# A change to a kernel

A Trainium2 kernel in raw Bass. Each change is traced through the code before it is run; then its result is given, and at the end why.

## The inputs

From the reference program:

~~~python
D_MODEL = 1024
BATCH = 1
SEQ = 256
DEPTH = 2
N_A = DEPTH // 2
N_B = DEPTH - N_A
HEAD_DIM = 64
MIX_WIDTH = D_MODEL
MEM_HEADS = 4
MEM_WIDTH = MEM_HEADS * HEAD_DIM
MEM_LEN = 256
CONV_CH = MIX_WIDTH - MEM_WIDTH
CONV_K = 3
NSA_HEADS = CONV_CH // HEAD_DIM
NSA_KV_GROUPS = 2
NSA_HPG = NSA_HEADS // NSA_KV_GROUPS
N_BRANCH = 3
NSA_Q_WIDTH = NSA_HEADS * HEAD_DIM
NSA_GATE_WIDTH = NSA_HEADS * N_BRANCH
CMP_LEN = 32
CMP_STRIDE = 16
CMP_HIDDEN = 256
SEL_BLOCK = 64
SEL_TOPK = 16
N_LOCAL_SEL = 2
WINDOW = 512
Q_BLOCK = 128
REL_BUCKETS = 32
REL_MAX_DIST = 1024
FF_DIM = 4 * D_MODEL
EPS = 1e-6
NEG = -1e30
FORCE_SCORE = 1e4
DEPTH_2 = 1
CHUNK = 64
NORM_EPS = 1e-6
RWKV_HEAD = 64
RWKV_WIDTH = D_MODEL
RWKV_HEADS = RWKV_WIDTH // RWKV_HEAD
DECAY_LORA = 64
AAA_LORA = 64
GATE_LORA = 128
RWKV_GN_EPS = 64e-5
RWKV_SPLITS = (RWKV_WIDTH, 2 * RWKV_WIDTH, 3 * RWKV_WIDTH, 3 * RWKV_WIDTH + DECAY_LORA, 3 * RWKV_WIDTH + DECAY_LORA + AAA_LORA)
SSD_WIDTH = 2 * D_MODEL
def setup_inputs(seed=0):
    out = dict(first_inputs(seed))
    for name, value in second_inputs(seed + 1).items():
        if name != "x":
            out[name + "_2"] = value
    return out
def setup_inputs(seed=0):
    import zlib
    import numpy as np
    out = dict(_drawn_inputs(seed))
    spreads = {}
    factors = {'b_q_gain': 5.214,
     'k_gain': 3.906,
     'mem_norm': 4.303,
     'mem_q_gain': 8.0,
     'mem_k_gain': 4.683,
     'b_gate_2': 3.558,
     'rwkv_w_decay_2': 4.713,
     'rwkv_k_k_2': 8.729,
     'rwkv_ln_g_2': 5.847,
     'rwkv_ln_b_2': 8.0,
     'ssd_norm_g_2': 3.428,
     'b_router_group_2': 38.469,
     'b_router_expert_2': 42.945,
     'cmp_pos': 2.811,
     'rwkv_r_k_2': 4.353,
     'ffn_norm_g_2': 4.361}
    for name, (base, spread) in spreads.items():
        noise = np.random.default_rng([zlib.crc32(name.encode()), seed]).standard_normal(out[name].shape)
        drawn = base * np.exp(spread * noise) if base else spread * noise
        out[name] = jnp.asarray(drawn.astype(out[name].dtype))
    for name, factor in factors.items():
        out[name] = (out[name] * factor).astype(out[name].dtype)
    return out
~~~

## The kernel

This version passes the check below. Parts that the changes do not touch are left out, as marked.

~~~python
from contextlib import ExitStack, contextmanager
import numpy as np
import concourse.bass as bass
from concourse import mybir
F32 = mybir.dt.float32
F32R = mybir.dt.float32r
BF16 = mybir.dt.bfloat16
I32 = mybir.dt.int32
ALU = mybir.AluOpType
ACT = mybir.ActivationFunctionType
AX = mybir.AxisListType
P = 128
S = 256
NT = S // P
D = 1024
KD = D // P
HD = 64
NEG = -1e30
EPS = 1e-6
# ... lines 20 to 34 left out
LORA = 64
CT = 64
CH = S // CT
R_COLS = 3 * RW + 2 * LORA + P
SW = 2048
SH = SW // HD
SG = 4
# ... lines 42 to 45 left out
NE, NG, EPG, DE = 32, 4, 8, 512
RING = 4
SLOTS = 64
FAR = 1024.0
UC = 512
# ... lines 51 to 88 left out
class Chain:
    def __init__(self, eng, sem):
        self.eng, self.sem, self.n = eng, sem, 0
# ... lines 92 to 94 left out
        self.eng.wait_ge(self.sem, self.n)
def three(pe, dst, left, right, start, stop):
    inside = not (start or stop)
# ... lines 98 to 103 stand in the diff
        self.src = []
        self.need = {}
        self.done = {}
        self.issued = 0
    def count(self):
        loads = [0] * RING
        for n, src in enumerate(self.src):
# ... lines 111 to 113 left out
    def view(self, n):
        _, kc, cols = self.src[n]
        return self.slots[:, n % RING, 0:kc * cols].rearrange("p (k c) -> p k c", k=kc)
# ... lines 117 to 120 left out
        src, kc, cols = self.src[n]
        before = [u for u in range(n - RING, -1, -RING) if self.src[u] is not None][:1]
        assert not before or before[0] < end
        if before and before[0] in self.done:
# ... lines 125 to 127 left out
    def prefetch(self, sp, end, ahead=0):
# ... lines 129 to 132 left out
def program(nc, a, out, at, dumps=()):
    with ExitStack() as ctx:
        seen = {}
        def sb(name, shape, dt=F32, on=None, side=None):
            seen[name] = seen.get(name, 0) + 1
            name = name if seen[name] == 1 else f"{name}_{seen[name]}"
            return (on or ctx).enter_context(nc.sbuf_tensor(name, shape, dt, side=side) if side
                                              else nc.sbuf_tensor(name, shape, dt))
        used, cooling = [], []
        def sem(name):
            used.append(nc.alloc_semaphore(name=f"{name}_{len(seen)}_{len(used)}"))
            return used[-1]
# ... lines 145 to 157 left out
        ps = ctx.enter_context(nc.psum_tensor("ps", [P, 8, 512], F32))
# ... lines 159 to 163 left out
        def c_(name):
            lo, hi = at[name]
            return const[:, lo:hi]
        ident = c_("ident")
# ... lines 168 to 176 left out
        stream = Stream(slots, [ctx.enter_context(nc.semaphore(f"weights_landed_{s}")) for s in range(RING)])
        unit = {}
# ... lines 179 to 186 left out
        def columns(w, c0, c1, rows=D):
# ... lines 188 to 225 left out
        def keep_warm(pe, n, bank=7):
            nought = c_("noughts").bitcast(BF16)
            for _ in range(n):
                pe.matmul(ps[:, bank], nought[:, 0:P], nought[:, 0:UC], start=True, stop=True)
        def stage(name, n_jobs, produce, consume, on_vector=lambda j: j % 2 == 0, uses=(), loads=(), ahead=0):
            full, free_v, free_a = sem(name + "_full"), sem(name + "_free_v"), sem(name + "_free_a")
# ... lines 232 to 236 left out
            with meeting() as block:
# ... lines 238 to 247 left out
                def _(dve):
                    chain = Chain(dve, chain_v)
                    for j in range(n_jobs):
                        if on_vector(j):
                            dve.wait_ge(full, j + 1)
                            consume(dve, j, bank(j), chain, True).then_inc(free_v, 1)
                @block.scalar
                def _(act):
                    chain = Chain(act, chain_a)
                    for j in range(n_jobs):
                        if not on_vector(j):
                            act.wait_ge(full, j + 1)
                            consume(act, j, bank(j), chain, False).then_inc(free_a, 1)
                @block.sync
                def _(sp):
                    for dst, src in loads:
                        sp.dma_start(dst, src).then_inc(loaded, 16)
                    if uses:
                        stream.prefetch(sp, max(dict(uses)) + 1, ahead)
# ... lines 267 to 273 stand in the diff
            followed, next_hi = sem(name + "_followed"), sem(name + "_next_hi")
            half_chunks = KD // 2
            n_banks = 8
# ... lines 277 to 290 left out
            with ExitStack() as on:
# ... lines 292 to 295 left out
                w_split = [sb(f"{name}_w_{part}", [P, depth, half_chunks * UC], F32R, on=on) for part in ("hi", "lo")]
                def piece(n):
# ... lines 298 to 300 left out
                    return raw, [p[:, n % depth, 0:half_chunks * cols].rearrange("p (k c) -> p k c", c=cols)
                                 for p in w_split]
                def steps(n):
# ... lines 304 to 310 stand in the diff
                                split_h(n, s)
                            split_w(n, s)
                    if own:
                        for g in range(depth, len(groups)):
                            split_h(g, slice(0, half_chunks))
                    for n in range(len(units)):
                        for p in (2 * n + depth, 2 * n + 1 + depth):
                            if p < n_pieces:
# ... lines 319 to 324 stand in the diff
                            for j in whole[0][n - 1] if n else ():
                                later(j)
                    if later:
                        for j in whole[0][-1]:
                            later(j)
                with meeting() as block:
# ... lines 331 to 335 left out
                    def _(pe):
                        keep_warm(pe, 8)
                        for n, (u, first_chunk, products) in enumerate(units):
                            for half in range(2):
                                _, w = piece(2 * n + half)
                                for step, (job, kind, c0, width, t, first, last) in \
# ... lines 342 to 347 left out
                                    if half == 0 and first and job >= n_banks:
                                        b = job - n_banks
                                        pe.wait_ge(free_v if on_vector(b) else free_a, nth(b))
                                    for k in range(step.start, step.stop):
# ... lines 352 to 358 left out
                                        else:
                                            mm = three(pe, bank(job)[:, 0:width],
                                                       [p[:, c, t * P:(t + 1) * P] for p in pair], wk,
                                                       start=begin, stop=end)
                                    if last and half == 1:
# ... lines 364 to 369 stand in the diff
                            keep_warm(pe, warm_after, quiet % n_banks)
                    @block.scalar
                    def _(act):
                        chain = Chain(act, chain_a)
                        def split_w(n, s):
                            u = units[n // 2][0]
                            act.wait_ge(stream.sems[u % RING], stream.need[u])
                            if n >= depth:
                                act.wait_ge(*whole[1][n - depth])
                            raw, w = piece(n)
                            act.activation(w[0][:, s, :], raw[:, s, :], ACT.Copy).then_inc(w_hi, 1)
                        def split_h(g, s):
                            c = slice(groups[g] + s.start, groups[g] + s.stop)
                            act.activation(pair[0][:, c, :], src[:, c, :], ACT.Copy).then_inc(h_hi, 1)
                        def empty(j):
                            if not on_vector(j):
                                act.wait_ge(full, j + 1)
                                consume(act, j, bank(j), chain, False).then_inc(free_a, 1)
                            if act_then:
                                act.wait_ge(free_v, nth(j))
                                act_then(act, j).then_inc(followed, 1)
                        def split_next():
                            w, raw, u = early
# ... lines 393 to 399 stand in the diff
                        def split_w(n, s):
                            dve.wait_ge(w_hi, after(n, s))
                            raw, w = piece(n)
                            dve.tensor_tensor(w[1][:, s, :], raw[:, s, :], w[0][:, s, :].bitcast(F32), ALU.subtract)\
                                .then_inc(w_lo, 1)
                        def split_h(g, s):
                            dve.wait_ge(h_hi, after(g, s))
                            c = slice(groups[g] + s.start, groups[g] + s.stop)
                            dve.tensor_tensor(pair[1][:, c, :], src[:, c, :], pair[0][:, c, :].bitcast(F32),
                                              ALU.subtract).then_inc(h_lo, 1)
                        def empty(j):
                            if on_vector(j):
                                dve.wait_ge(full, j + 1)
                                consume(dve, j, bank(j), chain, True).then_inc(free_v, 1)
                        def later(j):
                            dve.wait_ge(followed, j + 1)
                            dve_then(dve, j, chain)
                        def split_next():
                            w, raw, u = early
# ... lines 419 to 425 stand in the diff
                            sp.dma_start(dst, source).then_inc(loaded, 16)
                        for n, (u, _, _) in enumerate(units):
                            stream.done[u] = (w_lo, 2 * (n + 1) + 2)
                        stream.prefetch(sp, units[-1][0] + 1, ahead)
# ... lines 430 to 434 left out
        def token_products(u0, n_units, width=UC):
            return [(u0 + n, 0, [(n * NT + t, "token", 0, width, t, True, True) for t in range(NT)])
                    for n in range(n_units)]
        def copy(eng, vector, dst, src):
            return eng.tensor_copy(dst, src) if vector else eng.activation(dst, src, ACT.Copy)
        def feature_chunk(pe, u, c0, width, dst, src=None):
# ... lines 441 to 444 left out
        def token_tile(pe, u, c0, width, t, dst, src=None, first=True, last=True):
# ... lines 446 to 474 left out
        def col(name, i, n=1):
            tile, r = col_at[name]
            return cols[:, tile, r + i:r + i + n]
# ... lines 478 to 483 left out
        for name, _, n in gain_rows:
# ... lines 485 to 488 left out
        def gain(name, i=0, n=HD):
            lo = g_at[name][0] + i
            return gains[:, lo:lo + n]
        first = ctx.enter_context(ExitStack())
# ... lines 493 to 499 left out
        rows_landed = ctx.enter_context(nc.semaphore("rows_landed"))
# ... lines 501 to 706 left out
        def norm(name, src, outs, scaled=None, sync=None):
# ... lines 708 to 772 left out
            sums, means, roots, scale = (sem(f"{name}_{s}") for s in ("squares", "means", "roots", "scale"))
# ... lines 774 to 807 left out
        def attention(name, items, cat, cT=None):
# ... lines 809 to 819 left out
            with ExitStack() as on:
# ... lines 821 to 840 left out
                with meeting() as block:
# ... lines 842 to 853 left out
                        def turn(i):
                            it = items[i]
                            pe.wait_ge(scaled, i + 1)
                            if i:
                                pe.wait_ge(taken, i)
                            if it["kind"] == "c":
                                src = padded[:, it["t"]].rearrange("p h w -> p (h w)")
                                blocks = NH // 4
                            else:
                                src, blocks = packed(i), 8
                            for b in range(blocks):
                                mm = pe.transpose(turn_banks()[:, b * P:(b + 1) * P], src[:, b * P:(b + 1) * P], ident)
                            mm.then_inc(turned, 1)
# ... lines 867 to 891 left out
                    def _(dve):
                        chain = Chain(dve, chain_sem)
                        def maxima(i):
# ... lines 895 to 914 left out
                            for parity in range(2):
                                for k in range(it["per"] // 2):
                                    lo = k * 2 * it["keys"]
                                    last = dve.tensor_tensor(
# ... lines 919 to 963 left out
                    def _(act):
                        def exps(i):
# ... lines 966 to 974 left out
                            for s in range(2 * it["per"]):
                                lo = s * it["keys"]
# ... lines 977 to 980 left out
                                last = act.activation(packed(i)[:, lo:lo + it["keys"]], src, ACT.Exp,
                                                      bias=segments(top, i)[:, s:s + 1],
                                                      accum_out=segments(sums, i)[:, s:s + 1])
# ... lines 984 to 992 left out
                        def empty(i):
# ... lines 994 to 999 left out
                        for i in range(n + 2):
# ... lines 1001 to 1004 left out
                            if i >= 2:
                                empty(i - 2)
# ... lines 1007 to 1019 stand in the diff
                    mm = pe.transpose(bank[:, t * P:(t + 1) * P], src[:, t, j * P:(j + 1) * P], ident)
                return mm
            def consume(eng, j, bank, chain, vector):
                if scale is None:
# ... lines 1024 to 1028 left out
        def turn_into_pair(name, src, chunks, pair, scale=None):
            turned, led, left = sem(name + "_turned"), sem(name + "_hi"), sem(name + "_lo")
            with meeting() as block:
                @block.tensor
                def _(pe):
                    for c in range(chunks):
                        if c >= 8:
                            pe.wait_ge(left, c - 7)
# ... lines 1037 to 1040 left out
                def _(act):
                    for c in range(chunks):
                        act.wait_ge(turned, c + 1)
                        act.activation(pair[0][:, c, :], ps[:, c % 8, 0:S], ACT.Copy, scale=scale(c) if scale else 1.0)\
                            .then_inc(led, 1)
                @block.vector
                def _(dve):
                    for c in range(chunks):
                        dve.wait_ge(led, c + 1)
                        dve.scalar_tensor_tensor(pair[1][:, c, :], ps[:, c % 8, 0:S], scale(c) if scale else 1.0,
                                                 pair[0][:, c, :].bitcast(F32), ALU.mult, ALU.subtract)\
                            .then_inc(left, 1)
        def close_sums(pe, closed=None):
            nought = c_("noughts").bitcast(BF16)
            for b in range(4, 8):
                mm = pe.matmul(ps[:, b], nought[:, 0:P], nought[:, 0:UC], start=False, stop=True)
# ... lines 1057 to 1063 stand in the diff
            body = 2
            trips = n_units // RING
            pieces = 4
# ... lines 1067 to 1069 left out
            ups, rest, rect, squared, hid_hi, hid_lo, downs, closed, w_hi, w_lo = \
                (sem(f"mlp{layer}_{s}") for s in ("ups", "rest", "summed", "squared", "hid_hi", "hid_lo", "downs",
                                                  "closed", "w_hi", "w_lo"))
            nm = UC // P
            nb = nm // 2
            with ExitStack() as on:
                w_split = [(first, sb("mlp_w_" + part, [P, 2, KD * UC // 2], F32R, on=on))
                           for part, first in zip(("hi", "lo"), w_first)]
# ... lines 1078 to 1083 stand in the diff
                        return buf[0][:, j % SPLIT]
                    return buf[1][:, j % SPLIT - 2, :].rearrange("p (k c) -> p k c", k=2)
                def raw_piece(j):
                    kc = 4 if j % pieces < 2 else 2
                    return stream.view(u0 + j // 2)[:, (j % 2) * kc:(j % 2 + 1) * kc, :]
                def both(buf, b):
                    return buf[:, 2 * b:2 * b + 2, :].rearrange("p m s -> p (m s)")
# ... lines 1091 to 1130 stand in the diff
                        def split(i, j, free=None):
                            jj = j % (body * pieces)
                            u = u0 + jj // 2
# ... lines 1134 to 1138 left out
                            act.activation(piece_slot(w_split[0], jj), raw_piece(jj), ACT.Copy).then_inc(w_hi, 1)
                        def turn(i, b, last=False):
                            for m in range(nb):
                                done = i * (body * nb) + (b * nb + m + 1)
                                act.wait_ge(ups, done)
                                act.activation(rec[:, 2 * m:2 * m + 2, :], ps[:, 2 * m:2 * m + 2, S:], ACT.Copy)\
                                    .then_inc(rest, 1)
                                act.wait_ge(squared, done)
                                act.activation(both(hid[0], m), both(rec, m), ACT.Copy).then_inc(hid_hi, 1)
                            if not last:
                                j = (b + 1) * pieces
                                split(i, j)
                                split(i, j + 1)
# ... lines 1152 to 1159 stand in the diff
                        for b in range(body):
                            turn(trips - 1, b, last=b == body - 1)
                    @block.vector
                    def _(dve):
                        def split(i, j):
                            jj = j % (body * pieces)
                            dve.wait_ge(w_hi, i * (body * pieces) + (j + 1))
                            dve.tensor_tensor(piece_slot(w_split[1], jj), raw_piece(jj),
                                              piece_slot(w_split[0], jj).bitcast(F32), ALU.subtract).then_inc(w_lo, 1)
                        def turn(i, b, last=False):
                            for m in range(nb):
                                done = i * (body * nb) + (b * nb + m + 1)
                                dve.wait_ge(rest, done)
                                dve.tensor_tensor(rec[:, 2 * m:2 * m + 2, :], rec[:, 2 * m:2 * m + 2, :],
                                                  ps[:, 2 * m:2 * m + 2, 0:S], ALU.add).then_inc(rect, 1)
                                dve.wait_ge(rect, done)
                                dve.scalar_tensor_tensor(both(rec, m), both(rec, m), 0.0, both(rec, m), ALU.max, ALU.mult)\
                                    .then_inc(squared, 1)
                                dve.wait_ge(hid_hi, done)
                                dve.tensor_tensor(both(hid[1], m), both(rec, m), both(hid[0], m).bitcast(F32),
                                                  ALU.subtract).then_inc(hid_lo, 1)
                            if not last:
# ... lines 1182 to 1199 stand in the diff
                        with sp.Fori(0, trips - 1) as i:
                            for n in range(RING):
                                sp.wait_ge(w_lo, i * (body * pieces) + 2 * (n + 1))
                                sp.dma_start(stream.view(u0 + n), (up_v, down_v)[n % 2][i + 1, n // 2])\
# ... lines 1204 to 1208 left out
        def conv_layer(kn, first):
            with ExitStack() as on:
                nconv = CONV_CH // P
                cat = sb("cat", [P, KD, S], on=on)
# ... lines 1213 to 1225 left out
                units = [(u0 + n, 0, products[4 * n:4 * n + 4]) for n in range(5)]
# ... lines 1227 to 1242 left out
                def consume(eng, j, bank, chain, vector):
# ... lines 1244 to 1262 left out
                split_stage("a_in", units, consume, hT, on_vector=lambda j: j >= nconv, on_pool=query_roots,
                            ahead=RING - 1, warm_after=20)
                def turn(pe, j, bank):
                    of, pair = divmod(j, MW // P)
                    for t in range(NT):
                        src = (qn[:, t], kn[:, 1, t])[of]
                        mm = pe.transpose(bank[:, t * P:(t + 1) * P], src[:, pair * P:(pair + 1) * P], ident)
                    return mm
                stage("mem_turns", 2 * MW // P, turn, lambda eng, j, bank, chain, vector:
# ... lines 1272 to 1280 stand in the diff
                sq = sb("mq_sq", [P, NT, MW], on=on)
                st = sb("mq_st", [P, 2, NT, MH], on=on)
                head_norm(f"mq{layer}", [([heads(qn)], heads(q), heads(sq), st,
                                          gain("mem_q_gain", layer * HD), HD ** -0.5)], warm=12)
                turn_into(f"mq_turn{layer}", qn, MW // P, qT)
        def memory_item(layer, t, qT, chunk0, empty):
            rows = lambda parity: slice(parity * HD, (parity + 1) * HD)
            return dict(
# ... lines 1289 to 1294 left out
                empty=empty)
# ... lines 1296 to 1308 left out
        def shared_kv(sh, hkv, keys):
            with ExitStack() as on2:
# ... lines 1311 to 1323 left out
                def consume(eng, j, bank, chain, vector):
# ... lines 1325 to 1363 left out
                def turn(pe, j, bank):
                    for k in range(2):
                        mm = pe.transpose(bank[:, k * P:k * P + G * NC], hidden[:, j, k * P:(k + 1) * P],
                                          ident[0:G * NC, 0:G * NC])
                    return mm
# ... lines 1369 to 1386 left out
        def queries_and_keys(sh, keys, q, gates, mq, qT, mqT, dist):
# ... lines 1388 to 1400 left out
            with ExitStack() as on:
# ... lines 1402 to 1411 left out
                with meeting() as block:
# ... lines 1413 to 1508 left out
                    def _(dve):
# ... lines 1510 to 1515 left out
                        def scale(i, g, outs):
# ... lines 1517 to 1521 left out
                            for out_ in outs:
                                last = dve.tensor_tensor(out_, scaled, g.unsqueeze(1).unsqueeze(1).broadcast_to(shape),
# ... lines 1524 to 1548 left out
        def nsa_layer(sh, first, keys, held):
            with ExitStack() as on:
                cat = sb("cat", [P, KD, S], on=on)
# ... lines 1552 to 1574 left out
                for t in range(NT):
# ... lines 1576 to 1578 left out
                    for k0 in range(0, NH // 2, pairs):
# ... lines 1580 to 1594 left out
                        items.append(dict(
# ... lines 1596 to 1599 left out
                            bias=lambda parity, k, k0=k0, t=t, nk=nk:
                                dist[:, 2 * (k0 + k) + parity, falling(255 + t * P, nk)],
                            factors=[by_parity(gates[:, t, 2 * k0:2 * (k0 + pairs), 1:3])],
# ... lines 1603 to 1611 stand in the diff
                v = sb("rw_v", [P, RC, S], on=on)
                r = sb("rw_r", [P, RC, S], on=on)
                k = sb("rw_kraw", [P, RC, S], on=on)
                u0 = unit["rwkv"]
                w_da, w_g = by_a[:, 0, :], by_a[:, 1, :]
                with ExitStack() as on2:
                    shifted = sb("rw_shifted", [P, 2, S + 1], on=on2)
                    raw = lambda j: (r, k, v, lora)[j // RC][:, j % RC, :]
                    def consume(eng, j, bank, chain, vector):
# ... lines 1621 to 1646 left out
                turned, led = sem("ya_turned"), sem("ya_led")
# ... lines 1648 to 1670 left out
        def rwkv_prepare(on, lora, r, k, v, w_da, w_g, qr, bh, kh, kk, carry, bonus, gate):
# ... lines 1672 to 1694 left out
            with meeting() as block:
# ... lines 1696 to 1781 left out
                def _(dve):
# ... lines 1783 to 1809 left out
                    for h in range(2):
# ... lines 1811 to 1813 left out
                        last = dve.tensor_tensor(r_, r_, chunks(r, h), ALU.mult)
# ... lines 1815 to 1833 left out
        def rwkv_chunks(on, v, r, k, gate, bonus, qr, bh, kh, kk, carry):
# ... lines 1835 to 2000 left out
            with meeting() as block:
# ... lines 2002 to 2018 left out
                def _(dve):
                    chain = Chain(dve, work)
                    wide = lambda z: z.unsqueeze(2).broadcast_to([P, RC, HD])
                    def step(n, s, p):
# ... lines 2023 to 2028 left out
                        else:
# ... lines 2030 to 2032 left out
                            last = dve.tensor_tensor(by_head(states[:, (n + 1) % 2, p, :]), by_head(src),
# ... lines 2034 to 2110 left out
                            def unit_products(unit_n):
                                for n in (2 * unit_n, 2 * unit_n + 1):
                                    if n >= 6:
                                        pe.wait_ge(raw_out, 2 * (n - 5))
                                    _, w = piece(n)
                                    for i in range(2):
                                        for k in range(KD):
                                            if n == 0 and i == 0 and k in (0, KD // 2):
                                                pe.wait_ge(h_lo, 1 + k // (KD // 2))
                                                pe.wait_ge(w_lo, 1 + k // (KD // 2))
                                            elif n and i == 0 and k == 0:
                                                pe.wait_ge(w_lo, n + 2)
                                            mm = three(pe, chunk_bank(2 * n + i), [p[:, k, i * P:(i + 1) * P] for p in w],
                                                       [p[:, k, :] for p in h_pair], start=(k == 0), stop=(k == KD - 1))
                                    mm.then_inc(full, 1)
# ... lines 2126 to 2489 left out
        def project(name, u0, src, dst, parts=1, pair=None, depth=3, loads=()):
# ... lines 2491 to 2718 left out
                def view(n):
                    return slot(n).rearrange("p (k c) -> p k c", k=4 if n % 3 == 2 else KD)
# ... lines 2721 to 2841 left out
                        dve.tensor_copy(y_lo[:, :], c_("noughts")).then_inc(y_rest, 1)
                        dve.tensor_copy(spread[:, 1, :], c_("noughts")[:, 0:S]).then_inc(spread_ready, 1)
# ... lines 2844 to 2973 left out
        def final_norm(row, landed):
            with ExitStack() as on:
# ... lines 2976 to 2980 left out
                with meeting() as block:
# ... lines 2982 to 2992 left out
                    def _(dve):
                        dve.scalar_tensor_tensor(sq[:, 1, :], x[:, 1, :], 1.0 / D, x[:, 1, :], ALU.mult, ALU.mult,
                                                 accum_out=st[:, 0, 1:2]).then_inc(sums, 1)
# ... lines 2996 to 3001 left out
                    def _(pool):
                        pool.wait_ge(sums, NT)
# ... lines 3004 to 3014 stand in the diff
            with ExitStack() as opened:
                opening(sb("mem", [P, NT, D], on=opened), sb("rows", [P, 3, P], on=opened),
# ... lines 3017 to 3019 left out
            w_first = conv_layer(kn, ahead)
        block_mlp(0, w_first)
        ahead.close()
        with ExitStack() as on:
# ... lines 3024 to 3031 left out
            w_first = nsa_layer(sh, ahead, keys, held)
# ... lines 3033 to 3096 left out
~~~

## The check

Each version is built for the chip and then run in the instruction-level simulator with its race detector on. The run must end, and the outputs must be finite and agree with the reference within bounds. A version can fail by a data race, a semaphore race, a deadlock, NaN or inf, wrong values, a read of memory that it has not written, or a refusal by the build. The simulator fills memory that was never written with NaN and refuses most reads of bytes that still belong to an earlier tile. The race detector takes semaphore waits and drains, with what follows from them, as order. Queue order serves between TensorE's matmuls and transposes, except in the row-tile case below; on another engine it does not order a compute instruction's write after an earlier compute instruction's read, whatever the distance. It also counts as data races, when nothing orders them, two engines on one PSUM bank and 32-partition quadrant, reads included; two matmuls from different row tiles of one tiling mode into one bank and quadrant; and two Pool instructions in which different Q7 cores both read or both write the same 16 partitions, the cores being counted from each operand's start partition. A wait on an engine's compute instruction covers its earlier compute instructions. Most reads of SBUF or PSUM bytes last written under another tensor's name are refused, padding included.

## Change 1, to the kernel above

~~~diff
--- before.py
+++ after.py
@@ -98,6 +98,26 @@
     pe.matmul(dst, left[0], right[0], start=start, stop=False, skip_group_check=inside)
     pe.matmul(dst, left[0], right[1], start=False, stop=False, skip_group_check=inside)
     return pe.matmul(dst, left[1], right[0], start=False, stop=stop, skip_group_check=inside)
+class Turning:
+    def __init__(self, x, bank, ident, part, gain, turned, led, left):
+        self.x, self.bank, self.ident, self.part, self.gain = x, bank, ident, part, gain
+        self.turned, self.led, self.left = turned, led, left
+    def tensor(self, pe, x_ready=None):
+        if x_ready is not None:
+            pe.wait_ge(x_ready, NT)
+        for c in range(KD // 2):
+            for t in range(NT):
+                mm = pe.transpose(self.bank(c)[:, t * P:(t + 1) * P], self.x(t, c), self.ident)
+            mm.then_inc(self.turned, 1)
+    def scalar(self, act):
+        for c in range(KD // 2):
+            act.wait_ge(self.turned, c + 1)
+            act.activation(self.part[:, c, 0:S], self.bank(c), ACT.Copy, scale=self.gain(c)).then_inc(self.led, 1)
+    def vector(self, dve):
+        for c in range(KD // 2):
+            dve.wait_ge(self.led, c + 1)
+            dve.scalar_tensor_tensor(self.part[:, c, S:], self.bank(c), self.gain(c),
+                                     self.part[:, c, 0:S].bitcast(F32), ALU.mult, ALU.subtract).then_inc(self.left, 1)
 class Stream:
     def __init__(self, slots, sems):
         self.slots, self.sems = slots, sems
@@ -267,7 +287,7 @@
                     if loads:
                         sp.wait_ge(loaded, 16 * len(loads))
         def split_stage(name, units, consume, src, pair=None, depth=3, on_vector=lambda j: j % 2 == 0, loads=(),
-                        act_then=None, dve_then=None, on_pool=None, early=None, ahead=0, warm_after=0):
+                        act_then=None, dve_then=None, on_pool=None, early=None, ahead=0, warm_after=0, turning=None):
             full, used, free_v, free_a = (sem(f"{name}_{s}") for s in ("full", "used", "free_v", "free_a"))
             w_hi, w_lo, h_hi, h_lo = (sem(f"{name}_{s}") for s in ("w_hi", "w_lo", "h_hi", "h_lo"))
             chain_v, chain_a, loaded = sem(name + "_chain_v"), sem(name + "_chain_a"), sem(name + "_loaded")
@@ -304,7 +324,7 @@
                     return [slice(0, 1), slice(1, 2), slice(2, half_chunks)] if n == 0 else [slice(0, half_chunks)]
                 def after(n, s):
                     return n + 3 if s.stop == half_chunks else s.stop
-                def programme(split_w, split_h, empty, later=None, split_next=None):
+                def programme(split_w, split_h, empty, later=None, split_next=None, turn=None):
                     for n in range(min(depth, n_pieces)):
                         for s in steps(n):
                             if own and n < len(groups):
@@ -319,6 +339,8 @@
                                 split_w(p, slice(0, half_chunks))
                         if early and n == len(units) - 1:
                             split_next()
+                        if turn and n == len(units) - 1:
+                            turn()
                         for j in whole[0][n]:
                             empty(j)
                         if later:
@@ -364,6 +386,8 @@
                                         mm.then_inc(full, 1)
                                 if half == 0 or not products[-1][6]:
                                     mm.then_inc(used, 1)
+                                if turning and half == 0 and n == len(units) - 1:
+                                    turning.tensor(pe, free_v)
                         if warm_after:
                             quiet = max(0, n_full - n_banks)
                             pe.wait_ge(free_v if on_vector(quiet) else free_a, nth(quiet))
@@ -393,7 +417,8 @@
                             act.wait_ge(stream.sems[u % RING], stream.need[u])
                             for j in range(2):
                                 act.activation(w[0][:, j], raw(j), ACT.Copy).then_inc(next_hi, 1)
-                        programme(split_w, split_h, empty, split_next=split_next)
+                        programme(split_w, split_h, empty, split_next=split_next,
+                                  turn=turning and (lambda: turning.scalar(act)))
                     @block.vector
                     def _(dve):
                         chain = Chain(dve, chain_v)
@@ -419,7 +444,8 @@
                             for j in range(2):
                                 dve.wait_ge(next_hi, j + 1)
                                 dve.tensor_tensor(w[1][:, j], raw(j), w[0][:, j].bitcast(F32), ALU.subtract)
-                        programme(split_w, split_h, empty, later if dve_then else None, split_next)
+                        programme(split_w, split_h, empty, later if dve_then else None, split_next,
+                                  turning and (lambda: turning.vector(dve)))
                     @block.sync
                     def _(sp):
                         for dst, source in loads:
@@ -1007,13 +1033,21 @@
         def mlp_first(layer, on):
             u = unit[f"mlp{layer}"]
             w = [sb(f"mlp{layer}_w0_" + s, [P, 2, KD // 2, UC], F32R, on=on, side="right") for s in ("hi", "lo")]
-            return w, lambda j: stream.view(u)[:, j * KD // 2:(j + 1) * KD // 2, :], u
-        def add_projection(name, u0, src, early=None):
+            h_near = sb(f"mlp{layer}_h_near", [P, KD // 2, 2 * S], F32R, on=on, side="right")
+            return (w, lambda j: stream.view(u)[:, j * KD // 2:(j + 1) * KD // 2, :], u), h_near
+        def half_turning(name, layer, half, part, bank):
+            turned, led, left = (sem(f"{name}_{s}") for s in ("turned", "led", "left"))
+            c0 = half * KD // 2
+            return Turning(lambda t, c: x[:, t, (c0 + c) * P:(c0 + c + 1) * P], bank, ident, part,
+                           lambda c: col("mlp_norm", layer * KD + c0 + c), turned, led, left)
+        def add_projection(name, u0, src, early=None, layer=None, h_near=None):
             def consume(eng, j, bank, chain, vector):
                 half, t = divmod(j, NT)
                 dst = x[:, t, half * UC:(half + 1) * UC]
                 return eng.tensor_tensor(dst, dst, bank, ALU.add)
-            split_stage(name, token_products(u0, 2), consume, src, on_vector=lambda j: True, depth=2, early=early)
+            turning = h_near is not None and half_turning(name, layer, 0, h_near, lambda c: ps[:, 4 + c, 0:S])
+            split_stage(name, token_products(u0, 2), consume, src, on_vector=lambda j: True, depth=2, early=early,
+                        turning=turning)
         def turn_into(name, src, chunks, dst, dst0=0, scale=None):
             def produce(pe, j, bank):
                 for t in range(NT):
@@ -1057,7 +1091,7 @@
                 if closed is not None:
                     mm.then_inc(closed, 1)
             return mm
-        def mlp(layer, h_both, w_first):
+        def mlp(layer, h_near, h_far, w_first):
             u0 = unit[f"mlp{layer}"]
             assert u0 % RING == 0
             n_units = 2 * FF // UC
@@ -1078,6 +1112,12 @@
                 begun = sb("mlp_begun", [1, 2], on=on)
                 hid = [sb("mlp_hid_" + part, [P, nm, S], F32R, on=on) for part in ("hi", "lo")]
                 rec = sb("mlp_rec", [P, nm, S], on=on)
+                squares = sb("mlp_squares", [P, NT, D], on=on)
+                scale = sb("mlp_scale", [P, 2, NT], on=on)
+                summed, added, scale_made = (sem(f"mlp{layer}_{s}") for s in ("square_sums", "added", "scale_made"))
+                turning = half_turning(f"mlp{layer}", layer, 1, h_far,
+                                       lambda c: ps[:, 4 + c, 0:S])
+                h_part = lambda k: (h_near, h_far)[k // 4][:, k % 4, :]
                 acc = lambda t, h: ps[:, 4 + 2 * t + h]
                 def piece_slot(buf, j):
                     if j % SPLIT < 2:
@@ -1091,40 +1131,43 @@
                 with meeting() as block:
                     @block.tensor
                     def _(pe):
-                        nought = c_("noughts").bitcast(BF16)
-                        for t in range(NT):
-                            for h in range(2):
-                                pe.matmul(acc(t, h), nought[:, 0:P], nought[:, 0:UC], start=True, stop=False)
-                        with pe.Fori(0, trips) as i:
+                        def unit_products(i, b, first=False):
+                            w = [[piece_slot(p, b * pieces + half) for p in w_split] for half in range(2)]
+                            pe.wait_ge(w_lo, i * (body * pieces) + (b * pieces + 2))
+                            for m0 in range(0, nm, 2):
+                                for m, k in [(m0 + m, 4 * half + k) for half in range(2) for m in range(2)
+                                             for k in range(4)]:
+                                    if first and k == 4 and m == 0:
+                                        pe.wait_ge(turning.left, KD // 2)
+                                    hi, lo = (p[:, k % 4, m * P:(m + 1) * P] for p in w[k // 4])
+                                    if k:
+                                        pe.matmul(ps[:, m, 0:S], lo, h_part(k)[:, 0:S], start=False, stop=False,
+                                                  skip_group_check=True)
+                                    mm = pe.matmul(ps[:, m], hi, h_part(k), start=(k == 0),
+                                                   stop=(k == KD - 1), skip_group_check=True)
+                                    if not k:
+                                        pe.matmul(ps[:, m, 0:S], lo, h_part(k)[:, 0:S], start=False, stop=False,
+                                                  skip_group_check=True)
+                                mm.then_inc(ups, 1)
+                            for half in range(2):
+                                j = b * pieces + 2 + half
+                                w = [piece_slot(p, j) for p in w_split]
+                                pe.wait_ge(w_lo, i * (body * pieces) + (j + 1))
+                                pe.wait_ge(hid_lo, i * (body * nb) + (b * nb + half + 1))
+                                for k in range(2):
+                                    f = 2 * half + k
+                                    for t in range(NT):
+                                        for h in range(2):
+                                            mm = three(pe, acc(t, h), [p[:, f, t * P:(t + 1) * P] for p in hid],
+                                                       [p[:, k, h * UC:(h + 1) * UC] for p in w],
+                                                       start=first and f == 0, stop=False)
+                                mm.then_inc(downs, 1)
+                        turning.tensor(pe)
+                        for b in range(body):
+                            unit_products(0, b, first=b == 0)
+                        with pe.Fori(1, trips) as i:
                             for b in range(body):
-                                w = [[piece_slot(p, b * pieces + half) for p in w_split] for half in range(2)]
-                                pe.wait_ge(w_lo, i * (body * pieces) + (b * pieces + 2))
-                                for m in range(nm):
-                                    for k in range(KD):
-                                        hi, lo = (p[:, k % 4, m * P:(m + 1) * P] for p in w[k // 4])
-                                        if k:
-                                            pe.matmul(ps[:, m, 0:S], lo, h_both[:, k, 0:S], start=False, stop=False,
-                                                      skip_group_check=True)
-                                        mm = pe.matmul(ps[:, m], hi, h_both[:, k, :], start=(k == 0),
-                                                       stop=(k == KD - 1), skip_group_check=True)
-                                        if not k:
-                                            pe.matmul(ps[:, m, 0:S], lo, h_both[:, k, 0:S], start=False, stop=False,
-                                                      skip_group_check=True)
-                                    if m % 2:
-                                        mm.then_inc(ups, 1)
-                                for half in range(2):
-                                    j = b * pieces + 2 + half
-                                    w = [piece_slot(p, j) for p in w_split]
-                                    pe.wait_ge(w_lo, i * (body * pieces) + (j + 1))
-                                    pe.wait_ge(hid_lo, i * (body * nb) + (b * nb + half + 1))
-                                    for k in range(2):
-                                        f = 2 * half + k
-                                        for t in range(NT):
-                                            for h in range(2):
-                                                mm = three(pe, acc(t, h), [p[:, f, t * P:(t + 1) * P] for p in hid],
-                                                           [p[:, k, h * UC:(h + 1) * UC] for p in w],
-                                                           start=False, stop=False)
-                                    mm.then_inc(downs, 1)
+                                unit_products(i, b)
                         close_sums(pe, closed)
                     @block.scalar
                     def _(act):
@@ -1152,8 +1195,12 @@
                                 split(i, j + 2, (downs, i * (2 * body) + (2 * b + 1)))
                                 split(i, j + 3, (downs, i * (2 * body) + (2 * b + 2)))
                         act.activation(begun[:, 0:1], c_("noughts")[0:1, 0:1], ACT.Copy).then_inc(w_hi, 2)
+                        turning.scalar(act)
                         for j in range(2, SPLIT):
                             split(0, j)
+                        for t in range(NT):
+                            act.activation(squares[:, t, :], x[:, t, :], ACT.Square, scale=D ** -0.5,
+                                           accum_out=scale[:, 0, t:t + 1]).then_inc(summed, 1)
                         with act.Fori(0, trips - 1) as i:
                             for b in range(body):
                                 turn(i, b)
@@ -1182,18 +1229,24 @@
                                 for j in range((b + 1) * pieces, (b + 2) * pieces):
                                     split(i, j)
                         dve.tensor_copy(begun[:, 1:2], c_("noughts")[0:1, 0:1]).then_inc(w_lo, 2)
+                        turning.vector(dve)
                         for j in range(2, SPLIT):
                             split(0, j)
+                        dve.wait_ge(summed, NT)
+                        dve.tensor_scalar(scale[:, 0, :], scale[:, 0, :], EPS, None, ALU.add).then_inc(added, 1)
+                        dve.wait_ge(added, 1)
+                        dve.reciprocal(scale[:, 1, :], scale[:, 0, :]).then_inc(scale_made, 1)
                         with dve.Fori(0, trips - 1) as i:
                             for b in range(body):
                                 turn(i, b)
                         for b in range(body):
                             turn(trips - 1, b, last=b == body - 1)
+                        dve.wait_ge(scale_made, 1)
                         for t in range(NT):
                             for h in range(2):
                                 dve.wait_ge(closed, 2 * t + h + 1)
                                 part = x[:, t, h * UC:(h + 1) * UC]
-                                dve.tensor_tensor(part, part, acc(t, h), ALU.add)
+                                dve.scalar_tensor_tensor(part, acc(t, h), scale[:, 1, t:t + 1], part, ALU.mult, ALU.add)
                     @block.sync
                     def _(sp):
                         stream.prefetch(sp, u0)
@@ -1272,9 +1325,9 @@
                       copy(eng, vector, (qT[:, j] if j < 2 else mem_kT[:, 1, j - 2]), bank[:, 0:S]))
                 inner.close()
                 attention("mem_attn0", [memory_item(0, t, qT, nconv, [(1, 2, 4)]) for t in range(NT)], cat)
-                early = mlp_first(0, first)
-                add_projection("out0", unit["out0"], cat, early)
-                return early[0]
+                early, h_near = mlp_first(0, first)
+                add_projection("out0", unit["out0"], cat, early, 0, h_near)
+                return early[0], h_near
         def memory_queries(layer, q, qT):
             with ExitStack() as on:
                 qn = sb("mq_n", [P, NT, MW], on=on)
@@ -1603,9 +1656,9 @@
                             empty=[(0, 0, 4)] * (done == 4) + [(1, 0, 4)] * (done == NH // 2)))
                 attention("nsa", items, cat, cT)
                 inner.close()
-                early = mlp_first(1, first)
-                add_projection("out1", unit["out1"], cat, early)
-                return early[0]
+                early, h_near = mlp_first(1, first)
+                add_projection("out1", unit["out1"], cat, early, 1, h_near)
+                return early[0], h_near
         def rwkv(by_a):
             with ExitStack() as on:
                 lora = sb("rw_lora", [P, 2, S], on=on)
@@ -3004,11 +3057,10 @@
                         pool.tensor_scalar(st[:, 0, :], st[:, 0, :], EPS, None, ALU.add).then_inc(sums, 1)
                         pool.wait_ge(sums, NT + 1)
                         pool.tensor_tensor(st[:, 1, :], st[:, 0, :], c_("minus_half")[:, 0:NT], ALU.pow).then_inc(rooted, 1)
-        def block_mlp(layer, w_first):
+        def block_mlp(layer, first):
+            w_first, h_near = first
             with ExitStack() as on:
-                h_both = sb("mlp_h", [P, KD, 2 * S], F32R, on=on)
-                norm(f"mlp{layer}_norm", x, [("mlp_norm", layer * KD, [h_both[:, :, 0:S], h_both[:, :, S:]])])
-                mlp(layer, h_both, w_first)
+                mlp(layer, h_near, sb("mlp_h_far", [P, KD // 2, 2 * S], F32R, on=on), w_first)
         ahead = ctx.enter_context(ExitStack())
         with ExitStack() as on:
             kn = sb("mem_kn", [P, 2, NT, MW], on=on)
~~~

### Trace

1. Hunks in order.
- `Turning`: PE transposes four x chunks into `bank(c)`, ACT writes hi to `part[:, c, 0:S]`, DVE writes lo to `part[:, c, S:]`. Semaphores are turned, led, left.
- `split_stage` and `programme`: new `turning` and `turn`, called at the last unit on ACT and DVE, and on PE after half 0 of the last unit.
- `mlp_first`: adds `h_near`, [P,4,512] F32R on the right side, and returns a pair.
- `half_turning` and `add_projection`: x columns 0..511 through banks 4..7.
- `mlp`: `h_far`, `squares`, `scale`, three new semaphores, `unit_products`, trip 0 peeled, zeroing matmuls removed, rescale at the end.
- `conv_layer`, `nsa_layer`, `block_mlp`: pass the pair; the `norm` call and `h_both` go.

2. Is the deferred norm the same function? The hidden step is `max(rec,0)*rec`, so a positive token factor s leaves as s squared. `Square` with `scale=D ** -0.5` and `accum_out` gives the mean of x squared; adding EPS and taking `reciprocal` gives s squared. The factor sits at `scale[:, 1, t:t+1]`, partition = token, and `acc(t, h)` has token tile t on its partitions from `hid[:, f, t*P:(t+1)*P]`. The axes match. The gain is per feature, applied after the transpose where partitions are features, column `layer*KD + c0 + c` with c0 = 0 or 4. The body of `norm` is left out, but its old call named the same "mlp_norm" rows from `layer * KD`.

3. Does the early transpose see finished x? `token_products(u0, 2)` makes jobs 0,1 (unit 0, x columns 0..511) and jobs 2,3 (unit 1, columns 512..1023). PE reads columns 0..511 after `pe.wait_ge(free_v, 2)`. With `on_vector=lambda j: True`, DVE increments `free_v` at jobs 0,1 first, in order, so value 2 means both landed. Jobs 2,3 write other columns. Order holds.

4. Can these waits cycle? n_pieces is 4 and depth 2. ACT splits pieces 0,1, then at n=0 pieces 2,3 once PE has used 0,1. DVE follows and then empties jobs 0,1, giving free_v=2. At n=1, p=4,5 do not exist; both engines run `split_next`, then `turn`. PE needs piece 2, already split, then free_v 2, then transposes. ACT waits turned 1..4, DVE led 1..4, and only then DVE empties jobs 2,3. PE's half 1 needs piece 3, already split. `split_next` waits for a weight load; the printed release, `stream.done[u] = (w_lo, ...)`, is met by splits before `turn`. No cycle appears. The bodies of `prefetch` are left out.

5. Which banks meet? Four jobs, `n_banks = 8`; the definition of `bank` is left out, and a job's reuse wait begins only at `job >= n_banks`, so jobs 0..3 have four distinct banks, naturally 0..3. Turning uses 4..7. `keep_warm` writes bank 7 earlier on PE itself, which queue order covers. For bank 4+c: PE increments turned after both transposes, ACT reads, DVE reads after led. PE moves to another bank meanwhile. A transpose that clears bits in banks 4..7 leaves the open groups in job banks alone, since the zero region is one bank (the Trainium skill's PSUM page).

6. Operands of the turning. ACT: PSUM in, [P,1] gain, SBUF F32R out, the form of `turn_into_pair`. DVE: one PSUM tensor, one SBUF tensor, one SBUF pointer scalar, all from partition 0; the limit of one PSUM tensor input is kept. DVE reads hi only after led.

7. `mlp` opening. PE starts `turning.tensor(pe)` without a wait; x columns 512..1023 were written by DVE in the previous `meeting`. The body of `meeting` is left out; the old code relied on it for `h_both` and `w_first` likewise. ACT: begun (w_hi=2), turning, splits 2.. . DVE: begun (w_lo=2), turning, splits. PE waits w_lo 2, does k 0..3 of m=0 and m=1 from `h_near`, then at m=0,k=4 waits left 4. The list puts half outermost, so no k>=4 runs earlier. left=4 covers DVE's lo, and through led ACT's hi. All of `h_far` is written before its first read.

8. Does removing the zeroing matmuls lose a start? Banks 4..7 hold transposed x. `start=first and f == 0` holds only at b=0, trip 0, half=0, k=0, once for each (t,h): four groups over four distinct full banks. `three` then gives start=True on its first matmul only. Later f=1..3 and units add. The write to bank 4 comes after left=4 was waited for on PE, so DVE's and ACT's reads of the transposes are complete. The group stays open until `close_sums` stops it over the same 512 columns.

9. Up products interleaved. m0=0 alternates banks 0 and 1: k0..3 each, then k4..7 each. At k=0 the full-width hi matmul has start=True, then lo adds; stop is at k=7. Different banks, so starts do not clear one another. `ups` is incremented after bank m0+1 at k=7, which is PE's last: two a unit, as before. ACT waits 1 for banks 0,1 while PE writes 2,3. The next unit overwrites banks 0..3 only after hid_lo reached b*2+2.

10. Loop counts: n_units=16, trips=4, body=2. Peeled trip 0 gives ups 4, downs 4. `Fori(1, trips)` runs i=1,2,3; at i=1,b=0 the wait is w_lo 8+2=10, at i=3,b=1,half=1 it is 24+8=32. hid_lo ends at 12+4=16. ACT and DVE run i=0..2 plus the tail trips-1=3, producing the same totals.

11. Scale chain. ACT writes `scale[:, 0, 0]` and `[.., 1]`, each incrementing summed; DVE waits 2, adds EPS, waits added 1, takes the reciprocal, waits scale_made 1 before use. Same-engine read after write, which the Vector page says needs a semaphore, has one both times. ACT's reads of x precede DVE's final writes through summed=2; PE's reads precede through closed. The final instruction has acc in PSUM, part in SBUF and an SBUF scalar: legal.

12. Names: `early` is still (w, raw, u) for `w, raw, u = early`; `early[0]` is w. `block_mlp` unpacks the pair. The layer 1 call is left out, but passing `w_first` on suits it. For other `add_projection` calls `turning` is False and nothing runs.

13. Space. In `mlp`, h_near 8 + h_far 8 + squares 8 KiB replace h_both 16 KiB: +8 KiB and 16 bytes. In the out projection +8 KiB. Visible `mlp` tenants: slots 64, w_first 32, w_split 32, x 8, hid 8, rec 4, the new 24, about 172 KiB; constants and held tensors are left out, so the total cannot be formed against about 208.

14. Precision: the products take unnormalised x, but hi and lo round relatively, and relu squared of such values stays far from overflow in fp32.

15. Weighing: no race, lost start or cycle was found. The riskiest new access is the first down product overwriting banks 4..7 after the turning reads, closed by `pe.wait_ge(turning.left, KD // 2)`. The remaining doubts are space and the unseen `norm` gain convention. A pass is the forecast.

Verdict before the run: it passes the check (chance of passing: 83 in 100).

### Result

The version passed the check. It also gave the right result on a Trainium2 chip.

## Why change 1 passed

A near version failed with a data race:

~~~text
PsumBankConflict: PSUM bank conflict (core 0): Activation READ(ps) and the earlier PE WRITE(ps) both use PSUM bank 2, partitions 0-31, and nothing orders them: the earlier instruction is PE instruction #752 and engine Activation is only synchronized with PE instructions through #750.
Prior Instruction I-1546 :  PE Matmult out=[dt.float32@ps_set+1408:[[4096, 128], [1, 128]]] in=[dt.float32@const_set:[[2544, 128], [1, 128]], dt.float32@x_set+1664:[[2048, 128], [1, 128]]] start_tensor_calc=True stop_tensor_calc=True is_transpose=True tile_size=(128, 128) tile_position=(0, 0)  update:S[mlp0_turned_53_13]++1
[cut]
~~~

From that version to this one:

~~~diff
--- before.py
+++ after.py
@@ -1117,5 +1117,5 @@
                 summed, added, scale_made = (sem(f"mlp{layer}_{s}") for s in ("square_sums", "added", "scale_made"))
                 turning = half_turning(f"mlp{layer}", layer, 1, h_far,
-                                       lambda c: ps[:, 2 + c // 2, (c % 2) * S:(c % 2 + 1) * S])
+                                       lambda c: ps[:, 4 + c, 0:S])
                 h_part = lambda k: (h_near, h_far)[k // 4][:, k % 4, :]
                 acc = lambda t, h: ps[:, 4 + 2 * t + h]
@@ -1132,41 +1132,41 @@
                     @block.tensor
                     def _(pe):
-                        nought = c_("noughts").bitcast(BF16)
+                        def unit_products(i, b, first=False):
+                            w = [[piece_slot(p, b * pieces + half) for p in w_split] for half in range(2)]
+                            pe.wait_ge(w_lo, i * (body * pieces) + (b * pieces + 2))
+                            for m0 in range(0, nm, 2):
+                                for m, k in [(m0 + m, 4 * half + k) for half in range(2) for m in range(2)
+                                             for k in range(4)]:
+                                    if first and k == 4 and m == 0:
+                                        pe.wait_ge(turning.left, KD // 2)
+                                    hi, lo = (p[:, k % 4, m * P:(m + 1) * P] for p in w[k // 4])
+                                    if k:
+                                        pe.matmul(ps[:, m, 0:S], lo, h_part(k)[:, 0:S], start=False, stop=False,
+                                                  skip_group_check=True)
+                                    mm = pe.matmul(ps[:, m], hi, h_part(k), start=(k == 0),
+                                                   stop=(k == KD - 1), skip_group_check=True)
+                                    if not k:
+                                        pe.matmul(ps[:, m, 0:S], lo, h_part(k)[:, 0:S], start=False, stop=False,
+                                                  skip_group_check=True)
+                                mm.then_inc(ups, 1)
+                            for half in range(2):
+                                j = b * pieces + 2 + half
+                                w = [piece_slot(p, j) for p in w_split]
+                                pe.wait_ge(w_lo, i * (body * pieces) + (j + 1))
+                                pe.wait_ge(hid_lo, i * (body * nb) + (b * nb + half + 1))
+                                for k in range(2):
+                                    f = 2 * half + k
+                                    for t in range(NT):
+                                        for h in range(2):
+                                            mm = three(pe, acc(t, h), [p[:, f, t * P:(t + 1) * P] for p in hid],
+                                                       [p[:, k, h * UC:(h + 1) * UC] for p in w],
+                                                       start=first and f == 0, stop=False)
+                                mm.then_inc(downs, 1)
                         turning.tensor(pe)
-                        for t in range(NT):
-                            for h in range(2):
-                                pe.matmul(acc(t, h), nought[:, 0:P], nought[:, 0:UC], start=True, stop=False)
-                        with pe.Fori(0, trips) as i:
+                        for b in range(body):
+                            unit_products(0, b, first=b == 0)
+                        with pe.Fori(1, trips) as i:
                             for b in range(body):
-                                w = [[piece_slot(p, b * pieces + half) for p in w_split] for half in range(2)]
-                                pe.wait_ge(w_lo, i * (body * pieces) + (b * pieces + 2))
-                                for m0 in range(0, nm, 2):
-                                    for m, k in [(m0 + m, 4 * half + k) for half in range(2) for m in range(2)
-                                                 for k in range(4)]:
-                                        if k == 4 and m == m0 == 0:
-                                            pe.wait_ge(turning.left, KD // 2)
-                                        hi, lo = (p[:, k % 4, m * P:(m + 1) * P] for p in w[k // 4])
-                                        if k:
-                                            pe.matmul(ps[:, m, 0:S], lo, h_part(k)[:, 0:S], start=False, stop=False,
-                                                      skip_group_check=True)
-                                        mm = pe.matmul(ps[:, m], hi, h_part(k), start=(k == 0),
-                                                       stop=(k == KD - 1), skip_group_check=True)
-                                        if not k:
-                                            pe.matmul(ps[:, m, 0:S], lo, h_part(k)[:, 0:S], start=False, stop=False,
-                                                      skip_group_check=True)
-                                    mm.then_inc(ups, 1)
-                                for half in range(2):
-                                    j = b * pieces + 2 + half
-                                    w = [piece_slot(p, j) for p in w_split]
-                                    pe.wait_ge(w_lo, i * (body * pieces) + (j + 1))
-                                    pe.wait_ge(hid_lo, i * (body * nb) + (b * nb + half + 1))
-                                    for k in range(2):
-                                        f = 2 * half + k
-                                        for t in range(NT):
-                                            for h in range(2):
-                                                mm = three(pe, acc(t, h), [p[:, f, t * P:(t + 1) * P] for p in hid],
-                                                           [p[:, k, h * UC:(h + 1) * UC] for p in w],
-                                                           start=False, stop=False)
-                                    mm.then_inc(downs, 1)
+                                unit_products(i, b)
                         close_sums(pe, closed)
                     @block.scalar
~~~

The place most easily broken is where the four transposed chunks of x columns 512..1023 (eight transposes) rest in PSUM while ACT and DVE drain them. Here they use `ps[:, 4 + c, 0:S]`, one bank per chunk, and the up products before the wait touch only banks 0 and 1. Banks 4..7 are first rewritten by the down products of trip 0, after PE has passed `pe.wait_ge(turning.left, KD // 2)`. DVE raises `left` only after reading a bank and after `led`, so both readers are finished. `start=first and f == 0` opens the sums there, so the zeroing matmuls, which would have hit those banks before the wait, are gone.

The near version used `ps[:, 2 + c // 2, (c % 2) * S:(c % 2 + 1) * S]`: chunks 0 and 1 shared bank 2. ACT waits only for `turned` at c + 1, so its read of chunk 0 was ordered after the first chunk's transposes while PE could be writing chunk 1 into the same bank. The message shows this: bank 2, PE #752 against synchronisation through #750, two transposes per chunk. The printed transpose reads `x_set+1664`, column 640, which is chunk 1. The rule, no two engines on one bank and quadrant unordered, comes from the message and the PSUM page.

The trace in hindsight. The forecast was right. Step 8 decided it, with one bank per chunk. Step 5 says "PE moves to another bank meanwhile" of the out projection's turning; the turning in `mlp` has the same map `ps[:, 4 + c, 0:S]`, and there the near version lacked it. The trace did not repeat that check for `mlp`. Step 7's wait at m=0, k=4 stands. Recounted: `ups` 4 and `downs` 4 in trip 0; w_lo 10 at i=1, b=0 and 32 at the last piece; `hid_lo` 16 at the end. 

Step 5 guessed job banks 0..3, step 7 rested on the unseen body of `meeting`, step 4 on `prefetch`, step 2 on the body of `norm`, and step 13 could not form the space total. The pass shows that none of these hid a fault for the simulator and the build, though not which banks the jobs use; the right result was also seen on a chip.

To carry over. When PE transposes are drained by ACT and DVE chunk by chunk, check that no two chunks share a PSUM bank unless PE waits between them for both readers, or the readers wait for the last transpose into that bank and DVE also for ACT's last read of it. When such banks later become accumulators, check that the first `start=True` there follows a wait on the last reader.
